# A change to a kernel

A Trainium2 kernel in raw Bass. Each change is traced through the code before it is run; then its result is given, and at the end why.

## The inputs

From the reference program:

~~~python
D_MODEL = 1024
BATCH = 1
SEQ = 256
DEPTH = 2
GRID_W = 64
CTX_LEN = 256
N_MIXERS = 3
D_FF = 2816
N_MOD = 9
EPS = 1e-6
SSD_D_INNER = 2 * D_MODEL
SSD_HEAD_DIM = 64
SSD_N_HEADS = SSD_D_INNER // SSD_HEAD_DIM
SSD_N_GROUPS = 4
SSD_D_STATE = 128
SSD_CONV_W = 5
SSD_CHUNK = 128
SSD_GN = SSD_N_GROUPS * SSD_D_STATE
SSD_CONV_DIM = SSD_D_INNER + 2 * SSD_GN
SSD_IN_DIM = SSD_D_INNER + SSD_CONV_DIM + 2 * SSD_N_HEADS
POOL_WINDOWS = (2, 4, 8, 16)
POOL_GROUPS = 4
POOL_GROUP_DIM = D_MODEL // POOL_GROUPS
HY_ORDER = 2
HY_SHORT_W = 3
HY_EMB_DIM = 33
HY_BANDS = (HY_EMB_DIM - 1) // 2
HY_FILTER_HIDDEN = 64
HY_MAX_DECAY = math.log(1e-2) / 0.3
HY_MIN_DECAY = math.log(1e-2) / 1.5
MIX_WIDTH = 2 * D_MODEL
HEAD_DIM = 128
HGRN_WIDTH = MIX_WIDTH // 2
NSA_WIDTH = MIX_WIDTH - HGRN_WIDTH
HGRN_HEADS = HGRN_WIDTH // HEAD_DIM
NSA_HEADS = NSA_WIDTH // HEAD_DIM
NSA_KV_GROUPS = 2
NSA_HEADS_PER_GROUP = NSA_HEADS // NSA_KV_GROUPS
KV_WIDTH = NSA_KV_GROUPS * HEAD_DIM
def setup_inputs(seed=0):
    out = dict(first_inputs(seed))
    for name, value in second_inputs(seed + 1).items():
        if name != "x":
            out[name + "_2"] = value
    return out
def setup_inputs(seed=0):
    import zlib
    import numpy as np
    out = dict(_drawn_inputs(seed))
    spreads = {}
    factors = {'pool_b': 3.416, 'cmp_pos_k_2': 8.0, 'cmp_b1_k_2': 64.0, 'cmp_b1_v_2': 8.0}
    for name, (base, spread) in spreads.items():
        noise = np.random.default_rng([zlib.crc32(name.encode()), seed]).standard_normal(out[name].shape)
        drawn = base * np.exp(spread * noise) if base else spread * noise
        out[name] = __import__('jax').numpy.asarray(drawn.astype(out[name].dtype))
    for name, factor in factors.items():
        out[name] = (out[name] * factor).astype(out[name].dtype)
    return out
~~~

## The kernel

This version passes the check below. Parts that the changes do not touch are left out, as marked.

~~~python
from contextlib import ExitStack
import numpy as np
import concourse.bass as bass
from concourse import mybir
F32 = mybir.dt.float32
F32R = mybir.dt.float32r
U8 = mybir.dt.uint8
ALU = mybir.AluOpType
ACT = mybir.ActivationFunctionType
AX = mybir.AxisListType
P = 128
T = 256
TT = T // P
D = 1024
KB = D // P
# ... lines 16 to 19 left out
EPS = 1e-6
# ... lines 21 to 36 left out
CMP_BLOCK, CMP_STRIDE = 32, 16
NCMP = (T - CMP_BLOCK) // CMP_STRIDE + 1
ROT = 32
# ... lines 40 to 43 left out
ADA_CHUNKS = N_MOD * D // 256
# ... lines 45 to 51 left out
G = {}
_n = 0
for _name, _count in STREAM:
    G[_name] = _n
# ... lines 56 to 58 left out
NORMS = ["ctx_f0", "lat_f0", "ctx_ssd", "lat_ssd", "lat_f1", "l1_f0", "l1_pool", "l1_f1",
         "pre0", "post0", "pre1", "post1"]
N = {name: i for i, name in enumerate(NORMS)}
SPLIT_NORMS = [n for n in NORMS if n not in ("post0", "post1")]
NSP = {name: i for i, name in enumerate(SPLIT_NORMS)}
BY_TOKEN = {"lat_ssd": 3, "lat_f1": 3, "l1_f0": 3, "l1_pool": 3, "l1_f1": 4, "pre0": 2, "post0": 3,
# ... lines 65 to 68 left out
X_STAGES = ["load", "ffn0", "ffn1", "ssd_out", "ffn2", "ffn3", "pool", "ffn4", "final", "out0", "out1"]
XD = {name: 8 * (i + 1) for i, name in enumerate(X_STAGES)}
# ... lines 71 to 87 left out
def shape_constants():
    ident = np.eye(P, dtype=np.float32)
# ... lines 90 to 131 left out
def two_block_kernel(nc, a, out):
    ctx = ExitStack()
    with ctx:
        base = 16512
        KIB = 1024
# ... lines 137 to 149 left out
        u_hi, u_lo = u_hl[:, 0, :, :], u_hl[:, 1, :, :]
        scratch_at = top[0]
        scratch = fixed("scratch", [P, KB, T])
# ... lines 153 to 160 left out
        zero_col = fixed("zero_col", [P, 1])
        root_table = fixed("root_table", [P, 1])
        fold_cols = fixed("fold_cols", [P, KB, 2])
        fold_g = fixed("fold_g", [P, KB])
# ... lines 165 to 171 left out
        def over(name, shape, off, dt=F32):
            assert off + int(np.prod(shape[1:])) * (1 if dt == U8 else 4) <= room, (name, off, room)
            return nc.alloc_sbuf_tensor_at(name, shape, dt, offset=region + off)
# ... lines 175 to 181 left out
        both = streams[:, :, 0:2 * KB * T].rearrange("p s (h k t) -> p s h k t", h=2, k=KB)
# ... lines 183 to 191 left out
        rstd = [over(f"rstd{i}", [P, T], (62 + i) * KIB) for i in range(2)]
# ... lines 193 to 228 left out
        hq = over("hgrn_q", [P, H2, T], 0)
        hb = over("hgrn_b", [P, H2, T], 8 * KIB)
        hk = over("hgrn_k", [P, H2, T], 16 * KIB)
# ... lines 232 to 256 left out
        pt0 = over("pt_keys0", [P, H2, T], 72 * KIB)
        pt1 = over("pt_keys1", [P, H2, P], 80 * KIB)
# ... lines 259 to 264 stand in the diff
        keep_f, keep_b = consts[:, P:2 * P], consts[:, P + T:2 * P + T]
        causal = consts[:, P + 2 * T:2 * P + 2 * T]
# ... lines 267 to 273 left out
        def col(name):
            tile, at, n = ROWS[name]
            return cols[:, tile * P + at:tile * P + at + n]
        bank = [ctx.enter_context(nc.psum_tensor(f"bank{i}", [P, 512], F32)) for i in range(8)]
# ... lines 278 to 285 left out
        lo_done = [ctx.enter_context(nc.semaphore(f"lo_done{i}")) for i in range(SLOTS)]
        ada_in = [ctx.enter_context(nc.semaphore(f"ada_in{i}")) for i in range(ADA_FIRST)]
# ... lines 288 to 294 stand in the diff
             "conv_in", "conv_done", "conv_silu", "turned", "lat_kept", "ctx_kept", "state_done", "state_kept",
             "skip_done", "off_done", "off_added", "cb_done", "cb_kept", "cb_masked", "z_kept", "seg_done", "e_done", "m_done",
             "diag_done", "y_added", "gated", "g_root", "g_norm", "g_turned", "g_hi_kept", "g_ready")
        make("pool_first", "pool_kept", "pool_done", "pool_cols")
        make("proj_kept", "lev_diff", "lev_exp", "lev_ready", "lev_done", "lev_kept", "off_kept", "attn_zero", "lb_diff", "lb_exp",
# ... lines 300 to 306 left out
        S = sem
# ... lines 308 to 315 left out
        FFNS = [("ffn0", 0, 0), ("ffn1", 0, 0), ("ffn2", 0, 1), ("ffn3", 1, 0), ("ffn4", 1, 1)]
# ... lines 317 to 319 left out
        PROJ = ([(1024 + 256 * i, 256, False) for i in range(4)] + [(256 * i, 256, False) for i in range(4)]
                + [(2048 + 256 * i, 256, True) for i in range(4)]
                + [(5120, 256, False), (5376, 256, False), (5632, 256, False), (6144, 256, False),
                   (5888, 256, True), (6400, 256, True)]
# ... lines 324 to 329 stand in the diff
        DIAG_AT, AV_AT = 9, 27
        ROPE_AT = [16, 17, 22, 23, 24, 25]
# ... lines 332 to 334 left out
        row_src = {"ada_b0": a["ada_b"].rearrange("l (r p) -> (l r) p", p=P)[0:P],
# ... lines 336 to 339 left out
                   "pre": a["pre_norm_2"].rearrange("l (k p) -> (l k) p", p=P),
# ... lines 341 to 352 left out
        def _(sp):
            def load(c, src, n, j=0):
# ... lines 355 to 357 left out
                dst = raw[slot][:, 0:n]
                if len(src.shape) == 3:
                    dst = dst.rearrange("p (k n) -> p k n", k=src.shape[1])
                sp.dma_start(dst, src).then_inc(landed[slot], 16)
# ... lines 362 to 424 left out
        def _(pool):
            def load_ada(q, slot, layer):
                src = kxn(a["ada_w"][layer])[:, :, bass.ds((q - layer * ADA_CHUNKS) * 256, 256)]
                pool.dma_start(ada[slot][:, :, :], src).then_inc(ada_in[slot], 16)
            def load_ada_half(pair, half, layer):
                src = kxn(a["ada_w"][layer])[:, 4 * half:4 * half + 4,
# ... lines 431 to 489 left out
            pool.wait_ge(S["x_done"], XD["ssd_out"])
# ... lines 491 to 496 left out
            for l in range(DEPTH):
                pool.wait_ge(S["x_done"], XD["final"] if l == 0 else XD["out0"])
                pool.memset(attn[:, :, :, :], 0.0).then_inc(S["attn_zero"], 1)
                pool.wait_ge(S["scan_done"], l + 1)
                for lev, half in enumerate(LEVELS):
# ... lines 502 to 506 left out
                    pool.tensor_tensor(bv[:, :, 1, :], hv_[:, :, 1, :], ref, ALU.subtract).then_inc(S["lev_diff"], 1)
                    pool.tensor_tensor(bv[:, :, 0, :], ref, hv_[:, :, 0, :], ALU.subtract).then_inc(S["lev_diff"], 1)
                pool.wait_ge(S["av_done"], 4 * (l + 1))
                for kv in range(2):
                    pool.memset(win[kv][:, :, :, NCMP:16], 0.0).then_inc(S["win_made"], 1)
                    for half in range(2):
                        n0 = CMP_STRIDE * half
                        pos = col("pos_v" if kv else "pos_k")[:, CMP_BLOCK * l + n0:CMP_BLOCK * l + n0 + CMP_STRIDE]
                        src = kvc[:, kv, :, :].rearrange("p g (n b) -> p b g n", b=CMP_STRIDE)[:, :, :, half:half + NCMP]
# ... lines 516 to 519 left out
        def _(pe):
# ... lines 521 to 524 left out
            def take(c, j=0):
                pe.wait_ge(lo_done[c % SLOTS], c // SLOTS + 1 + j)
            def norm(name, bk=3):
                n = N[name]
                for k in range(KB):
                    pe.wait_ge(S["squares"], KB * n + k + 1)
# ... lines 531 to 536 stand in the diff
                    pe.wait_ge(S["fold_cols"], 3)
                for k in range(KB):
                    pe.wait_ge(S["squares"], KB * n + k + 1)
                    for tile in range(TT):
                        dst = b[:, 2 * tile:2 * tile + 2] if fold else b[:, tile:tile + 1]
                        m = pe.matmul(dst, scratch[:, k, tile * P:(tile + 1) * P],
# ... lines 543 to 548 stand in the diff
                                  rstd[n % 2][:, tile:tile + 1].to_broadcast([P, P]), ident, start=True, stop=True)
                m.then_inc(S["rstd_spread"], 1)
            def ada_sums(slots, loads, bk, by_half):
                for slot in slots:
                    pe.wait_ge(ada_in[slot], 16 * loads)
                for k in range(KB):
                    for blk in range(4):
# ... lines 556 to 559 left out
                        m = pe.matmul(bank[bk][strip:strip + 32, 0:P], scv[:, k, :], w,
# ... lines 561 to 564 left out
            def ada_turn(pair, bk, at, buf):
                pe.wait_ge(S["ada_rows"], pair + 1)
                pe.transpose(bank[bk][:, at:at + P], ada_rows[buf][:, :], ident).then_inc(S["ada_turned"], 1)
            def ada_turn_one(pair):
                pe.wait_ge(S["ada_done"], pair + 1)
                for blk in range(4):
# ... lines 571 to 597 stand in the diff
                                k == 0, k == KB - 1)
                return m
            def project_tokens(c, bk, n, uh, ul):
                take(c)
                wh, wl = chunk(c, KB, n)
                for tile in range(TT):
                    t = slice(tile * P, (tile + 1) * P)
                    for k in range(KB):
                        m = mm3(bank[bk][:, tile * n:(tile + 1) * n], uh[:, k, t], ul[:, k, t], wh[:, k, :],
                                wl[:, k, :], k == 0, k == KB - 1)
                return m
            def ffn(i, beside=None):
                name, l, s = FFNS[i]
                g = G[name]
                uh, ul = (uc_hi, uc_lo) if i == 0 else (u_hi, u_lo)
                m0 = ADA_FIRST // 2 + (ADA_FFN // 2) * i
                pairs = FP * i
                def hidden(c, bk, u_from=None, j=0, between=None):
                    take(c, j)
                    if u_from is not None:
                        first_products(c, bk, uh, ul, u_from).then_inc(S["chunk_used"], 1)
# ... lines 619 to 627 left out
                    m.then_inc(S["chunk_used"], 1)
# ... lines 629 to 687 left out
            for t in range(ROW_TILES):
                n = P if t < ROW_TILES - 1 else LAST_ROWS
                dst = bank[t // 4][:, (t % 4) * P:(t % 4) * P + n]
# ... lines 691 to 935 left out
            def turn_probs(l, br, n):
# ... lines 937 to 941 left out
                for hh in range(4):
                    h = 4 * half + hh
                    src = (pr0[:, h, :], pr1[:, h, 0:P], pr1[:, h, P:T])[part]
# ... lines 945 to 957 left out
            def compress(l, i):
# ... lines 959 to 961 left out
                if i % 2 == 0:
                    pe.wait_ge(S["proj_kept"], NP_ * l + 29 + kv)
# ... lines 964 to 968 left out
                m.then_inc(S["chunk_used"], 1)
            def sum_parts(l, kv):
                pe.wait_ge(S["cmp_parts"], 2 * l + kv + 1)
                n = 0
                for r in range(2):
                    for s in range(2):
                        m = pe.matmul(bank[5 + kv][:, 256:288], cmp_parts[0:64, kv, r * P:(r + 1) * P],
                                      ident[0:64, 32 * s:32 * s + 32], start=n == 0, stop=n == 3)
                        n += 1
                m.then_inc(S["cmp_summed"], 1)
            def rope(l, r):
                src = ksw[0:ROT, r, :, :] if r < 2 else nq[0:ROT, 2 * (r - 2):2 * (r - 2) + 2, :]
                pe.wait_ge(S["proj_kept"], NP_ * l + (15, 16, 19, 20, 21, 22)[r])
                if r or l:
                    pe.wait_ge(S["rope_done"], 6 * l + r)
# ... lines 984 to 997 stand in the diff
                    if i >= 3:
# ... lines 999 to 1007 stand in the diff
                    if i == DIAG_AT:
                        level(l, -1)
# ... lines 1010 to 1106 left out
                for o in range(4):
                    for kh in range(2):
# ... lines 1109 to 1112 left out
                        if o == 3 and kh == 0:
                            pe.wait_ge(S["squares"], 8 * N[f"post{l}"] + 2)
                        out_chunk(G[f"out{l}"] + 2 * o + kh, o, kh, o % 3, fin_hi, fin_lo)
                norm_by_token(f"post{l}")
            pe.wait_ge(S["x_done"], XD["out1"])
# ... lines 1118 to 1124 left out
        def _(act):
            def hi(c, slot, loads, n=CH, first=False):
                act.wait_ge(landed[slot], 16 * loads)
                if not first:
                    act.wait_ge(S["chunk_used"], c - 2)
                nc.scalar.activation(whi[slot][:, 0:n], raw[slot][:, 0:n], ACT.Copy).then_inc(S["hi_done"], 1)
            def hi_at(c):
                if c < CHUNKS:
                    hi(c, c % SLOTS, c // SLOTS + 1, CHUNK_FLOATS.get(c, CH), c < SLOTS)
            def squares(name, src, ready):
                if name not in ("ctx_f0", "lat_f0", "ctx_ssd"):
                    nc.scalar.activation(root_table[:, :], zero_col[:, :], ACT.Sqrt)
# ... lines 1137 to 1142 stand in the diff
                n = N[name]
                act.wait_ge(S["stat_done"], n + 1)
# ... lines 1145 to 1152 stand in the diff
            def shifted(l, s, v):
                return lambda k: mods[l][:, 8 * 3 * s + k, v:v + 1]
            def ffn(i, beside=None):
                g = G[FFNS[i][0]]
# ... lines 1157 to 1159 left out
                def silu(j, c):
                    act.wait_ge(S["chunk_used"], c + 1)
                    nc.scalar.activation(hs[:, :], bank[0][:, :], ACT.Silu).then_inc(S["silu_done"], 1)
                def h_rounded(j, to=h_hi):
                    act.wait_ge(S["mult_done"], pairs + j)
                    nc.scalar.activation(to[:, :, :].rearrange("p k t -> p (k t)"), hf[:, :], ACT.Copy)\
# ... lines 1166 to 1189 left out
            nc.scalar.activation(scv[:, :, 0], col("c"), ACT.Silu).then_inc(S["silu_c"], 1)
            nc.scalar.activation(scv[:, :, 1], col("c_ctx"), ACT.Silu).then_inc(S["silu_c"], 1)
# ... lines 1192 to 1286 left out
            def group_roots(g0, g1):
                act.wait_ge(S["act_step"], 2 * g1)
                nc.scalar.activation(small[:, 24 + 2 * g0:24 + 2 * g1], small[:, 16 + 2 * g0:16 + 2 * g1], ACT.Sqrt,
                                     bias=EPS, scale=1.0 / 512).then_inc(S["g_root"], 1)
            def g_rounded(u):
                act.wait_ge(S["g_turned"], u + 1)
                for kk in range(2):
                    k = 2 * u + kk
                    nc.scalar.activation(g_hi[:, k, :], bank[G_BANKS[u % 4]][:, kk * T:(kk + 1) * T], ACT.Identity,
                                         scale=col("ssd_norm")[:, k:k + 1], bias=0.0).then_inc(S["g_hi_kept"], 1)
# ... lines 1297 to 1337 left out
            for l in range(DEPTH):
                for i, name in enumerate(("cmp_w2_k_2", "cmp_w2_v_2")):
                    act.dma_start(w2[:, l, i, :], a[name][l]).then_inc(S["w2_in"], 16)
            for g in range(len(WINDOWS)):
                if g < len(WINDOWS) - 1:
                    act.wait_ge(S["pool_first"], g + 1)
                else:
                    act.wait_ge(S["chunk_used"], G["pool"] + 1)
                nc.scalar.activation(pq[:, :, g, :], bank[4 + g][:, :].rearrange("p (t n) -> p t n", t=TT), ACT.Copy)\
                    .then_inc(S["pool_kept"], 1)
            squares("l1_f1", x, after("pool"))
            root("l1_f1")
            rounded("l1_f1", u_hi, shifted(1, 2, 0))
            ffn(4)
# ... lines 1352 to 1358 stand in the diff
                    nc.scalar.activation(r[:, 0:TT], r[:, 12:12 + TT], ACT.Sqrt).then_inc(S["root_done"], 1)
                    act.wait_ge(S["fold_sum"], 3)
                    nc.scalar.activation(r[:, 4:4 + TT], r[:, 16:16 + TT], ACT.Sqrt, bias=EPS, scale=1.0 / D)\
# ... lines 1362 to 1379 stand in the diff
                    if i == 4:
                        act.wait_ge(S["hgrn_step_v"], 3 * l + 1)
                        nc.scalar.activation(scratch[:, :, :], scratch[:, :, :], ACT.Exp).then_inc(S["hgrn_step_a"], 1)
                        act.wait_ge(S["hgrn_step_a"], 3 * l + 1)
                        nc.scalar.activation(qk[:, :, :], scratch[:, :, :], ACT.Ln, bias=1.0)\
                            .then_inc(S["hgrn_step_a"], 1)
                    if i == 5:
                        act.wait_ge(S["hgrn_step_v"], 3 * l + 3)
                        nc.scalar.activation(hk[:, :, :], hk[:, :, :], ACT.Exp).then_inc(S["hgrn_step_a"], 1)
                        if l:
                            nc.scalar.activation(qk[:, :, :], scratch[:, :, :], ACT.Exp).then_inc(S["hgrn_step_a"], 1)
                    if i == 6 and l:
                        act.wait_ge(S["hgrn_step_v"], 3 * l + 4)
                        nc.scalar.activation(scratch[:, :, :], qk[:, :, :], ACT.Ln).then_inc(S["hgrn_step_a"], 1)
# ... lines 1394 to 1398 left out
                    if i == LEVEL_AT(0):
                        act.wait_ge(S["lev_done"], (NL + 1) * l + 2)
                        for b in range(2):
                            nc.scalar.activation(attn_off[:, 4 * b:4 * b + 4, :].rearrange("p h t -> p (h t)"),
                                                 bank[b][:, :], ACT.Copy).then_inc(S["off_kept"], 1)
                    if i == AV_AT:
                        for b in range(4):
                            act.wait_ge(S["av_done"], 4 * l + b + 1)
                            nc.scalar.activation(o_h[:, 2 * b:2 * b + 2, :].rearrange("p h t -> p (h t)"),
                                                 bank[b][:, :], ACT.Copy).then_inc(S["o_kept"], 1)
                            nc.scalar.activation(scratch[:, 2 * b:2 * b + 2, :].rearrange("p h t -> p (h t)"),
                                                 bank[b][:, :], ACT.Square).then_inc(S["o_sq"], 1)
# ... lines 1411 to 1432 left out
                def keep_turned(br, n):
# ... lines 1434 to 1439 left out
                    into = (pt0[:, h0:h0 + 4, 0:P], pt0[:, h0:h0 + 4, P:T], pt1[:, h0:h0 + 4, :])[part]
# ... lines 1441 to 1446 left out
                def hidden_silu(kv):
# ... lines 1448 to 1450 left out
                    nc.scalar.activation(hid[:, :, :].rearrange("p g n -> p (g n)"),
                                         bank[5 + kv][:, 256:288], ACT.Silu,
                                         bias=col("b1_v" if kv else "b1_k")[:, l:l + 1]).then_inc(S["cmp_silu"], 1)
# ... lines 1454 to 1496 left out
                for o in range(4):
                    for kh in range(2):
                        i = 35 + 2 * o + kh
                        if kh:
                            act.wait_ge(S["chunk_used"], c0 + i + 1)
                            nc.scalar.activation(y_out[:, 2 * o:2 * o + 2, :].rearrange("p k t -> p (k t)"),
                                                 bank[o % 3][:, :], ACT.Copy).then_inc(S["out_kept"], 1)
                            for blk in range(2):
                                nc.scalar.activation(scratch[:, 2 * o + blk, :], bank[o % 3][:, blk * T:(blk + 1) * T],
                                                     ACT.Square).then_inc(S["squares"], 1)
# ... lines 1507 to 1509 left out
            for n in (0, 2):
                act.wait_ge(S["x_out_turned"], n + 1)
                nc.scalar.activation(x_out[:, n // 2, 0:512], bank[4 + n][:, :], ACT.Copy).then_inc(S["x_out_kept"], 1)
        @block.vector
        def _(ve):
            steps = [0]
            def step():
                steps[0] += 1
                return steps[0]
# ... lines 1519 to 1523 left out
            def lo_at(c):
                if c < CHUNKS:
                    lo(c, CHUNK_FLOATS.get(c, CH))
            def recip(name):
                n = N[name]
                ve.wait_ge(S["root_done"], n + 1)
                c = slice(0, TT if name in BY_TOKEN else T)
                ve.reciprocal(rstd[n % 2][:, c], rms[n % 2][:, c]).then_inc(S["recip_done"], 1)
            def spread(name):
                if name not in BY_TOKEN:
                    ve.wait_ge(S["recip_done"], N[name] + 1)
                    return rstd[N[name] % 2][:, :]
                ve.wait_ge(S["rstd_spread"], NBT[name] + 1)
                return bank[BY_TOKEN[name]][:, T:2 * T]
            def modulation(l, s, v):
                ve.wait_ge(S["mods_done"], ADA_CHUNKS * l + 4 * (3 * s + 2))
                at = 8 * (3 * s + 1)
                g0 = 8 * (3 * l + s)
# ... lines 1542 to 1554 stand in the diff
                                                dst_hi[:, b, :].bitcast(F32), ALU.add, ALU.subtract)\
# ... lines 1556 to 1561 stand in the diff
            def ada_keep(pair):
                ve.wait_ge(S["ada_turned"], pair + 1)
                ve.tensor_tensor(mods_all[:, bass.ds(4 * pair, 4), :],
                                 bank[3][:, 0:P].rearrange("p (b v) -> p b v", v=32)[:, :, 0:2],
                                 cols[:, bass.ds(4 * pair, 4)].unsqueeze(2).to_broadcast([P, 4, 2]), ALU.add)\
# ... lines 1567 to 1588 left out
            def ffn(i, beside=None):
                name, l, s = FFNS[i]
                g = G[name]
                dst, v = (xc, 1) if i == 0 else (x, 0)
                m0 = ADA_FIRST // 2 + (ADA_FFN // 2) * i
                pairs = FP * i
                def mult(j, used=None, hh=h_hi, hl=h_lo):
                    ve.wait_ge(S["silu_done"], pairs + j)
                    ve.wait_ge(S["chunk_used"], g + 3 * j - 1 if used is None else used)
# ... lines 1598 to 1634 left out
                lo_at(g + 3 * FP + 1)
                ve.wait_ge(S["mods_done"], ADA_CHUNKS * l + 4 * (6 * s + 3))
                at = 8 * (6 * s + 2)
                ve.tensor_scalar(gate[:, :], mods[l][:, at:at + 8, v], 0.5, None, ALU.mult).then_inc(S["dve_step"], 1)
                ve.wait_ge(S["dve_step"], step())
                for b in range(KB):
                    if b < 6:
                        ve.wait_ge(S["y_done"], 3 * i + b // 2 + 1)
                    else:
                        ve.wait_ge(S["chunk_used"], g + 3 * FP)
# ... lines 1645 to 1650 stand in the diff
            ve.tensor_copy(cols[:, 4 * P:4 * P + LAST_ROWS], bank[1][:, 0:LAST_ROWS]).then_inc(S["cols_done"], 1)
            for n in range(8):
                ve.wait_ge(S["x_turned"], n + 1)
                pr = n % 4
                ve.tensor_copy((xc, x)[n // 4][:, 2 * pr:2 * pr + 2, :].rearrange("p k t -> p (k t)"),
                               bank[4 + pr][:, :]).then_inc(S["x_done"], 1)
# ... lines 1657 to 1673 left out
            def masks():
                ve.wait_ge(S["mask_in"], 16)
                ve.tensor_copy(level_mask[:, :, :], mask_in[:, :, :]).then_inc(S["dve_step"], 1)
                step()
                ve.memset(fold_cols[:, :, 0], 1.0).then_inc(S["fold_cols"], 1)
                ve.tensor_tensor(fold_cols[:, :, 1], col("final_g"), col("final_g"), ALU.mult).then_inc(S["fold_cols"], 1)
                ve.tensor_tensor(fold_g[:, :], col("final_g"), col("pre")[:, 0:KB], ALU.mult).then_inc(S["fold_cols"], 1)
                ve.tensor_tensor(lbc[:, 0, :], lg[:, 0, :], lg[:, 1, :], ALU.max).then_inc(S["dve_step"], 1)
# ... lines 1682 to 1686 left out
                ve.tensor_tensor(lbc[:, 0, :], e2[:, 0, :], e2[:, 1, :], ALU.add).then_inc(S["dve_step"], 1)
# ... lines 1688 to 1693 left out
                ve.tensor_tensor(lbc[:, 0, :], e2[:, 0, :], e2[:, 1, :], ALU.add).then_inc(S["dve_step"], 1)
                ve.wait_ge(S["dve_step"], step())
                ve.tensor_tensor(e2[:, 1, :], lbc[:, 0, :], e2[:, 0, :], ALU.subtract).then_inc(S["dve_step"], 1)
                ve.wait_ge(S["dve_step"], step())
                ve.tensor_scalar(e2[:, 1, :], e2[:, 1, :], 0.0, None, ALU.max).then_inc(S["dve_step"], 1)
                ve.wait_ge(S["dve_step"], step())
                ve.tensor_scalar(lbc[:, 0, :], e2[:, 1, :], 2.0 ** -64, None, ALU.max).then_inc(S["dve_step"], 1)
                ve.tensor_scalar(lbc[:, 1, :], e2[:, 1, :], -1.0, 1.0, ALU.mult, ALU.add).then_inc(S["dve_step"], 1)
# ... lines 1702 to 1728 left out
            ve.tensor_scalar(t3, e_, 2.0, None, ALU.add).then_inc(S["dve_step"], 1)
# ... lines 1730 to 1732 left out
            ve.tensor_tensor(z_, e_, t3, ALU.mult).then_inc(S["dve_step"], 1)
            ve.wait_ge(S["dve_step"], step())
            ve.tensor_tensor(z2, z_, z_, ALU.mult).then_inc(S["dve_step"], 1)
            ve.wait_ge(S["dve_step"], step())
            ve.tensor_scalar(pl, z2, 1.0 / 15, None, ALU.mult).then_inc(S["dve_step"], 1)
            for odd in (13, 11, 9, 7, 5, 3):
                ve.wait_ge(S["dve_step"], step())
                ve.scalar_tensor_tensor(pl, pl, 1.0 / odd, z2, ALU.add, ALU.mult).then_inc(S["dve_step"], 1)
            ve.wait_ge(S["dve_step"], step())
            ve.scalar_tensor_tensor(pl, pl, 1.0, z_, ALU.add, ALU.mult).then_inc(S["dve_step"], 1)
            ve.tensor_scalar(t1, v_, 0.0, None, ALU.max).then_inc(S["dve_step"], 1)
# ... lines 1744 to 1746 left out
            ve.scalar_tensor_tensor(dt, pl, 2.0, t1, ALU.mult, ALU.add).then_inc(S["dve_step"], 1)
            ve.wait_ge(S["dve_step"], step())
            ve.tensor_scalar(t1, dt, acol[R, 2:3], -1.0, ALU.mult, ALU.mult).then_inc(S["dve_step"], 1)
# ... lines 1750 to 1756 left out
            ve.tensor_copy(q_rows[RF, :], sum_f[:, 0:T]).then_inc(S["dve_step"], 1)
            ve.memset(acol[RF, 3:4], 0.0).then_inc(S["dve_step"], 1)
            ve.tensor_copy(acol[RB, 3:4], sum_b[:, T - 1:T]).then_inc(S["dve_step"], 1)
# ... lines 1760 to 1771 left out
            def ctx_keep(i):
                xi = i - 4
                src = bank[2][:, :].rearrange("p (t n) -> p t n", t=TT)
# ... lines 1775 to 1792 left out
            def conv(i):
# ... lines 1794 to 1798 left out
                for w in range(CONV_W):
                    if w:
                        ve.wait_ge(S["dve_step"], steps[0])
                    for blk in range(2):
                        acc = cacc[:, blk, 0:ns, :]
                        src = cpad[i % 2][:, blk, 0:ns, w:w + T]
# ... lines 1805 to 1841 left out
                        ve.tensor_tensor(yg, yg, tmp_off[:, (n - 1) % 2, :], ALU.add).then_inc(S["dve_step"], 1)
# ... lines 1843 to 1955 left out
                ve.tensor_tensor(x[:, b, :], x[:, b, :], scratch[:, b, :], ALU.add).then_inc(S["x_done"], 1)
# ... lines 1957 to 1960 left out
            def folded_recip():
                n = N["pre0"]
                r, b = rms[n % 2], bank[BY_TOKEN["pre0"]][:, 0:2 * TT].rearrange("p (t s) -> p t s", s=2)
                ve.wait_ge(S["stat_done"], n + 1)
                ve.tensor_scalar(r[:, 8:8 + TT], b[:, :, 0], EPS / D, EPS * EPS, ALU.mult, ALU.add)\
                    .then_inc(S["fold_sum"], 1)
                ve.wait_ge(S["fold_sum"], 1)
                ve.scalar_tensor_tensor(r[:, 12:12 + TT], b[:, :, 1], 1.0 / D, r[:, 8:8 + TT], ALU.mult, ALU.add)\
                    .then_inc(S["fold_sum"], 1)
                ve.tensor_copy(r[:, 16:16 + TT], b[:, :, 0]).then_inc(S["fold_sum"], 1)
                recip("pre0")
                ve.wait_ge(S["final_root"], 1)
                ve.reciprocal(rstd[n % 2][:, 4:4 + TT], r[:, 4:4 + TT]).then_inc(S["final_recip"], 1)
            def final_x():
                ve.wait_ge(S["final_spread"], 1)
                for k in range(KB):
                    ve.scalar_tensor_tensor(x[:, k, :], bank[3][:, 0:T], col("final_g")[:, k:k + 1], x[:, k, :],
                                            ALU.mult, ALU.mult).then_inc(S["x_done"], 1)
            def softmax_scale(l, total, w, gate_):
                ve.tensor_scalar(w, total, 1e-30, None, ALU.max).then_inc(S["dve_step"], 1)
# ... lines 1981 to 1983 left out
                ve.wait_ge(S["proj_kept"], NP_ * l + 23)
                ve.tensor_tensor(w, w, gate_, ALU.mult).then_inc(S["dve_step"], 1)
# ... lines 1986 to 1988 left out
            def rope(t, sin, cos, ps, shape):
                tmp = rtmp[:, 0:shape[1], 0:shape[2]]
                ve.tensor_tensor(tmp, ps, sin.unsqueeze(1).to_broadcast(shape), ALU.mult).then_inc(S["dve_step"], 1)
                ve.tensor_tensor(t, t, cos.unsqueeze(1).to_broadcast(shape), ALU.mult).then_inc(S["dve_step"], 1)
# ... lines 1993 to 1995 left out
            def keep_level(l, i):
# ... lines 1997 to 2001 left out
                for b in range(4):
                    ve.copy_predicated(flat[:, 4 * b:4 * b + 4, :],
# ... lines 2004 to 2021 stand in the diff
                        if i == LEVEL_AT(lev) + 1:
                            keep_level(l, lev)
                    for lev in range(NL):
                        if i == LEVEL_AT(lev) - 1:
                            bv = halves((qk, scratch)[lev % 2], LEVELS[lev])
                            ve.wait_ge(S["lev_exp"], NL * l + lev + 1)
                            ve.wait_ge(S["proj_kept"], kept + 8)
                            ve.tensor_tensor(bv[:, :, 1, :], bv[:, :, 1, :], halves(hq, LEVELS[lev])[:, :, 1, :], ALU.mult)
                            ve.tensor_tensor(bv[:, :, 0, :], bv[:, :, 0, :], halves(hk, LEVELS[lev])[:, :, 0, :], ALU.mult)\
                                .then_inc(S["lev_ready"], 1)
                    if i == NP_ - 1:
                        ve.wait_ge(S["proj_kept"], kept + 27)
# ... lines 2034 to 2046 left out
                    if i == 4:
                        ve.wait_ge(S["proj_kept"], kept + 4)
                        ve.scalar_tensor_tensor(scratch[:, :, :], hk[:, :, :], -1.0, hk[:, :, :], ALU.mult, ALU.min)\
                            .then_inc(S["hgrn_step_v"], 1)
                    if i == 5:
                        ve.wait_ge(S["hgrn_step_a"], aa + 2)
                        ve.scalar_tensor_tensor(scratch[:, :, :], hk[:, :, :], 0.0, qk[:, :, :], ALU.min, ALU.subtract)\
                            .then_inc(S["hgrn_step_v"], 1)
                        ve.wait_ge(S["hgrn_step_v"], va + 2)
                        ve.tensor_tensor(hk[:, :, :], scratch[:, :, :], hk[:, :, :], ALU.subtract)\
                            .then_inc(S["hgrn_step_v"], 1)
                    if i == 6 and l:
                        ve.wait_ge(S["hgrn_step_a"], aa + 4)
# ... lines 2060 to 2107 left out
                def keep_turned(br, n):
# ... lines 2109 to 2114 left out
                    into = (pt0[:, h0:h0 + 4, 0:P], pt0[:, h0:h0 + 4, P:T], pt1[:, h0:h0 + 4, :])[part]
# ... lines 2116 to 2135 left out
                ve.tensor_reduce(c_max, sc, AX.X, ALU.max).then_inc(S["dve_step"], 1)
                ve.wait_ge(S["dve_step"], step())
                ve.tensor_scalar(c_max, c_max, -1e20, None, ALU.max).then_inc(S["dve_step"], 1)
# ... lines 2139 to 2143 left out
                ve.tensor_reduce(c_sum, pc, AX.X, ALU.add).then_inc(S["dve_step"], 1)
# ... lines 2145 to 2173 left out
                for hp in range(4):
                    hs2 = slice(2 * hp, 2 * hp + 2)
                    ve.wait_ge(S["fin_hi_done"], 8 * l + 4 + hp + 1)
                    ve.tensor_tensor(fin_lo[:, H2 + 2 * hp:H2 + 2 * hp + 2, :], scratch[:, hs2, :],
                                     fin_hi[:, H2 + 2 * hp:H2 + 2 * hp + 2, :].bitcast(F32), ALU.subtract)\
                        .then_inc(S["fin_done"], 1)
                for i in range(35, 42):
                    lo_at(c0 + i + 3)
                recip(f"post{l}")
                n = N[f"post{l}"]
                r = spread(f"post{l}")
                for k in range(KB + 1):
                    if k < KB:
                        ve.scalar_tensor_tensor(scratch[:, k, :], r, col("post")[:, 8 * l + k:8 * l + k + 1],
                                                y_out[:, k, :], ALU.mult, ALU.mult).then_inc(S["scaled"], 1)
                    if k:
# ... lines 2190 to 2195 stand in the diff
_INS = ("x", "c", "ctx", "c_ctx", "ada_w", "ada_b", "norm_g", "ffn_w_gate", "ffn_w_up", "ffn_w_down", "ssd_w_in",
        "ssd_conv_w", "ssd_conv_b", "ssd_a_log", "ssd_dt_bias", "ssd_d", "ssd_norm_g", "ssd_w_out", "pool_w", "pool_b",
        "pool_scale", "final_g", "pre_norm_2", "post_norm_2", "w_in_2", "hgrn_lb_logits_2", "hgrn_out_norm_2",
# ... lines 2199 to 2214 left out
~~~

## The check

Each version is built for the chip and then run in the instruction-level simulator with its race detector on. The run must end, and the outputs must be finite and agree with the reference within bounds. A version can fail by a data race, a semaphore race, a deadlock, NaN or inf, wrong values, a read of memory that it has not written, or a refusal by the build. The simulator fills memory that was never written with NaN and refuses most reads of bytes that still belong to an earlier tile.

## Change 1, to the kernel above

~~~diff
--- before.py
+++ after.py
@@ -259,6 +259,9 @@
         ptc = over("pt_cmp", [P, H2, T], 16 * KIB)
         prc = over("p_cmp", [P, TT, H2, 16], 84 * KIB)
         y_out = over("y_out", [P, KB, T], 72 * KIB)
+        ax_hl = over("ax_hl", [P, 2, KB, T], 32 * KIB, F32R)
+        ax_hi, ax_lo = ax_hl[:, 0, :, :], ax_hl[:, 1, :, :]
+        late_rstd = over("late_rstd", [P, T], 71 * KIB)
         x_out = over("x_out", [P, TT, D], 24 * KIB)
         ident = consts[:, 0:P]
         rtmp = consts[0:ROT, P:P + 2 * T].rearrange("p (g t) -> p g t", t=T)
@@ -288,7 +291,7 @@
         make("hi_done", "chunk_used",
              "ada_half", "ada_done", "ada_rows", "ada_acc", "ada_turned", "mods_done", "silu_c",
              "cols_turned", "cols_done", "x_turned", "x_done",
-             "squares", "stat_done", "root_done", "fold_cols", "fold_sum", "final_root", "final_recip", "final_spread", "recip_done", "rstd_spread", "scaled", "u_hi_done", "u_done",
+             "squares", "stat_done", "root_done", "fold_cols", "fold_sum", "final_root", "final_recip", "final_spread", "recip_done", "rstd_spread", "ax_hi_done", "ax_done", "scaled", "u_hi_done", "u_done",
              "silu_done", "mult_done", "h_hi_done", "h_done", "y_done",
              "dve_step", "act_step")
         make("dt_taken", "dt_exp", "dt_cols", "tok_turned", "tok_done", "q_stored",
@@ -324,6 +327,7 @@
                 + [(4096 + 256 * i, 256, False) for i in range(4)] + [(6656, 24, True)]
                 + [(3072 + 256 * i, 256, False) for i in range(4)] + [(6680 + 256 * i, 256, False) for i in range(4)])
         NP_ = len(PROJ)
+        LATE = 4
         TURNS = [(0, 0), (0, 1), (1, 0), (2, 0), (1, 1), (2, 1)]
         NL = len(LEVELS)
         LEVEL_AT = lambda i: 11 + 2 * i
@@ -531,6 +535,9 @@
                     m = pe.matmul(bank[bk][:, 0:T], ones[:, :], scratch[:, k, :], start=k == 0, stop=k == KB - 1)
                 m.then_inc(S["stat_done"], 1)
             def norm_by_token(name):
+                token_stat(name)
+                token_spread(name)
+            def token_stat(name):
                 n, b = N[name], bank[BY_TOKEN[name]]
                 fold = name == "pre0"
                 if fold:
@@ -543,6 +550,8 @@
                                       fold_cols[:, k, :] if fold else ones[:, 0:1],
                                       start=k == 0 and tile == 0, stop=k == KB - 1, skip_group_check=True)
                 m.then_inc(S["stat_done"], 1)
+            def token_spread(name):
+                n, b = N[name], bank[BY_TOKEN[name]]
                 pe.wait_ge(S["recip_done"], n + 1)
                 for tile in range(TT):
                     m = pe.matmul(b[:, T + tile * P:T + (tile + 1) * P],
@@ -571,27 +580,29 @@
                     m = pe.matmul(bank[3][:, blk:blk + 1], ada_acc[:, blk * P:(blk + 1) * P], ones[:, 0:1],
                                   start=True, stop=True)
                 m.then_inc(S["ada_turned"], 1)
-            def first_products(c, bk, uh, ul, u_from):
+            def first_products(c, bk, uh, ul, u_from, hi_kept="u_hi_done", kept="u_done"):
                 wh, wl = chunk(c, KB, 256)
                 for k in range(KB):
-                    pe.wait_ge(S["u_hi_done"], u_from + k + 1)
+                    pe.wait_ge(S[hi_kept], u_from + k + 1)
                     for blk in range(2):
                         f = slice(blk * P, (blk + 1) * P)
                         o = bank[bk][:, blk * T:(blk + 1) * T]
                         pe.matmul(o, wh[:, k, f], uh[:, k, :], start=k == 0 and blk == 0, stop=False,
                                   skip_group_check=True)
                         pe.matmul(o, wl[:, k, f], uh[:, k, :], start=False, stop=False, skip_group_check=True)
-                    pe.wait_ge(S["u_done"], u_from + k + 1)
+                    pe.wait_ge(S[kept], u_from + k + 1)
                     for blk in range(2):
                         m = pe.matmul(bank[bk][:, blk * T:(blk + 1) * T], wh[:, k, blk * P:(blk + 1) * P], ul[:, k, :],
                                       start=False, stop=k == KB - 1, skip_group_check=True)
                 return m
-            def project(c, bk, uh, ul, u_from=None):
+            def project(c, bk, uh, ul, u_from=None, between=None):
                 take(c)
                 if u_from is not None:
                     return first_products(c, bk, uh, ul, u_from)
                 wh, wl = chunk(c, KB, 256)
                 for blk in range(2):
+                    if blk and between:
+                        between()
                     f = slice(blk * P, (blk + 1) * P)
                     for k in range(KB):
                         m = mm3(bank[bk][:, blk * T:(blk + 1) * T], wh[:, k, f], wl[:, k, f], uh[:, k, :], ul[:, k, :],
@@ -984,14 +995,15 @@
                 pe.matmul(bank[7][0:ROT, :], rot, src, start=True, stop=True).then_inc(S["roped"], 1)
             pe.wait_ge(S["w2_in"], 64)
             for l in range(DEPTH):
-                norm_by_token(f"pre{l}")
-                if l == 0:
-                    pe.wait_ge(S["final_recip"], 1)
-                    for tile in range(TT):
-                        m = pe.matmul(bank[3][:, tile * P:(tile + 1) * P],
-                                      rstd[N["pre0"] % 2][:, 4 + tile:5 + tile].to_broadcast([P, P]), ident,
-                                      start=True, stop=True)
-                    m.then_inc(S["final_spread"], 1)
+                def spread_late():
+                    token_spread(f"pre{l}")
+                    if l == 0:
+                        pe.wait_ge(S["final_recip"], 1)
+                        for tile in range(TT):
+                            m = pe.matmul(bank[3][:, tile * P:(tile + 1) * P],
+                                          rstd[N["pre0"] % 2][:, 4 + tile:5 + tile].to_broadcast([P, P]), ident,
+                                          start=True, stop=True)
+                        m.then_inc(S["final_spread"], 1)
                 g = G[f"proj{l}"]
                 kept = NP_ * l
                 for i, (_c, n, tok) in enumerate(PROJ):
@@ -999,9 +1011,16 @@
                         pe.wait_ge(S["proj_kept"], kept + i - 2)
                     if tok:
                         m = project_tokens(g + i, 4 + i % 3, n, u_hi, u_lo)
+                    elif i == 0:
+                        take(g)
+                        m = first_products(g, 4, ax_hi, ax_lo, 8 * l, "ax_hi_done", "ax_done")
+                    elif i < LATE:
+                        m = project(g + i, 4 + i % 3, ax_hi, ax_lo, None, spread_late if i == 1 else None)
                     else:
-                        m = project(g + i, 4 + i % 3, u_hi, u_lo, None if i else 8 * NSP[f"pre{l}"])
+                        m = project(g + i, 4 + i % 3, u_hi, u_lo, 8 * NSP[f"pre{l}"] if i == LATE else None)
                     m.then_inc(S["chunk_used"], 1)
+                    if i == 0:
+                        token_stat(f"pre{l}")
                     for lev in range(len(LEVELS)):
                         if i == LEVEL_AT(lev):
                             level(l, lev)
@@ -1137,6 +1156,14 @@
                 for k in range(KB):
                     act.wait_ge(S["x_done"], ready(k))
                     nc.scalar.activation(scratch[:, k, :], src[:, k, :], ACT.Square).then_inc(S["squares"], 1)
+            def squares_and_parts(l, ready):
+                nc.scalar.activation(root_table[:, :], zero_col[:, :], ACT.Sqrt)
+                g = col("pre")[:, 8 * l:8 * l + 8] if l else fold_g
+                for k in range(KB):
+                    act.wait_ge(S["x_done"], ready(k))
+                    nc.scalar.activation(ax_hi[:, k, :], x[:, k, :], ACT.Identity, scale=g[:, k:k + 1], bias=0.0)\
+                        .then_inc(S["ax_hi_done"], 1)
+                    nc.scalar.activation(scratch[:, k, :], x[:, k, :], ACT.Square).then_inc(S["squares"], 1)
             def after(stage):
                 return lambda k: XD[stage] - KB + k + 1
             def root(name, bk=3):
@@ -1145,8 +1172,8 @@
                 c = slice(0, TT if name in BY_TOKEN else T)
                 nc.scalar.activation(rms[n % 2][:, c], bank[BY_TOKEN.get(name, bk)][:, c], ACT.Sqrt, bias=EPS, scale=1.0 / D)\
                     .then_inc(S["root_done"], 1)
-            def rounded(name, dst, shift):
-                for k in range(KB):
+            def rounded(name, dst, shift, ks=range(KB)):
+                for k in ks:
                     act.wait_ge(S["scaled"], 8 * NSC[name] + k + 1)
                     nc.scalar.activation(dst[:, k, :], scratch[:, k, :], ACT.Identity, bias=shift(k))\
                         .then_inc(S["u_hi_done"], 1)
@@ -1352,7 +1379,9 @@
             def pairs_of(t, n=256):
                 return t[:, 0:TT * n].rearrange("p (t n) -> p t n", t=TT)
             for l in range(DEPTH):
-                squares(f"pre{l}", x, after("ffn4" if l == 0 else "out0"))
+                squares_and_parts(l, after("ffn4" if l == 0 else "out0"))
+                c0 = G[f"proj{l}"]
+                hi_at(c0 + 2)
                 if l == 0:
                     r = rms[N["pre0"] % 2]
                     act.wait_ge(S["fold_sum"], 2)
@@ -1362,18 +1391,22 @@
                         .then_inc(S["final_root"], 1)
                 else:
                     root(f"pre{l}")
-                rounded(f"pre{l}", u_hi, lambda k: zero_col[:, 0:1])
-                c0 = G[f"proj{l}"]
-                hi_at(c0 + 2)
-                dst = ([(hk[:, 2 * i:2 * i + 2, :], ACT.Copy) for i in range(4)]
-                       + [(hq[:, 2 * i:2 * i + 2, :], ACT.Copy) for i in range(4)]
+                hi_at(c0 + 3)
+                rounded(f"pre{l}", u_hi, lambda k: zero_col[:, 0:1], range(0, KB // 2))
+                hi_at(c0 + 4)
+                rounded(f"pre{l}", u_hi, lambda k: zero_col[:, 0:1], range(KB // 2, KB))
+                hi_at(c0 + 5)
+                hi_at(c0 + 6)
+                dst = ([None] * LATE + [(hq[:, 2 * i:2 * i + 2, :], ACT.Copy) for i in range(4)]
                        + [(hv[:, :, 256 * i:256 * i + 256], ACT.Copy) for i in range(4)]
                        + [(kvc[:, i, :, :], ACT.Copy) for i in range(2)] + [(ksw[:, i, :, :], ACT.Copy) for i in range(2)]
                        + [(vsw[:, i, :, :], ACT.Copy) for i in range(2)]
                        + [(nq[:, 2 * i:2 * i + 2, :], ACT.Copy) for i in range(4)] + [(gates[:, :, :], ACT.Sigmoid)]
                        + [(szh[:, 2 * i:2 * i + 2, :], ACT.Silu) for i in range(4)]
                        + [(snz[:, 2 * i:2 * i + 2, :], ACT.Silu) for i in range(4)])
-                for i, (into, fn) in enumerate(dst):
+                act.wait_ge(S["proj_kept"], NP_ * l + LATE)
+                for i in range(LATE, NP_):
+                    into, fn = dst[i]
                     act.wait_ge(S["chunk_used"], c0 + i + 1)
                     nc.scalar.activation(into, pairs_of(bank[4 + i % 3], PROJ[i][1]), fn).then_inc(S["proj_kept"], 1)
                     hi_at(c0 + i + 3)
@@ -1542,13 +1575,13 @@
                 ve.scalar_tensor_tensor(mod_a[:, :], mods[l][:, at:at + 8, v], 1.0, col("norm_g")[:, g0:g0 + 8],
                                         ALU.add, ALU.mult).then_inc(S["dve_step"], 1)
                 ve.wait_ge(S["dve_step"], step())
-            def apply(name, src, scale, shift, dst_hi, dst_lo):
+            def apply(name, src, scale, shift, dst_hi, dst_lo, k0=0, k1=KB):
                 r = spread(name)
-                for k in range(KB + 1):
-                    if k < KB:
+                for k in range(k0, k1 + 1):
+                    if k < k1:
                         ve.scalar_tensor_tensor(scratch[:, k, :], r, scale[:, k:k + 1], src[:, k, :],
                                                 ALU.mult, ALU.mult).then_inc(S["scaled"], 1)
-                    if k:
+                    if k > k0:
                         b = k - 1
                         ve.wait_ge(S["u_hi_done"], 8 * NSP[name] + k)
                         ve.scalar_tensor_tensor(dst_lo[:, b, :], scratch[:, b, :], shift(b),
@@ -1556,6 +1589,11 @@
                             .then_inc(S["u_done"], 1)
             def shifted(l, s, v):
                 return lambda k: mods[l][:, 8 * 3 * s + k, v:v + 1]
+            def part_rest(l, k):
+                g = col("pre")[:, 8 * l:8 * l + 8] if l else fold_g
+                ve.wait_ge(S["ax_hi_done"], 8 * l + k + 1)
+                ve.scalar_tensor_tensor(ax_lo[:, k, :], x[:, k, :], g[:, k:k + 1], ax_hi[:, k, :].bitcast(F32),
+                                        ALU.mult, ALU.subtract).then_inc(S["ax_done"], 1)
             def ada_copy(pair, bk, buf):
                 ve.wait_ge(S["ada_done"], pair + 1)
                 ve.tensor_copy(ada_rows[buf][:, :], bank[bk][:, 0:P]).then_inc(S["ada_rows"], 1)
@@ -1645,6 +1683,10 @@
                     ve.scalar_tensor_tensor(dst[:, b, :], bank[4 + b // 2][:, (b % 2) * T:(b % 2 + 1) * T],
                                             gate[:, b:b + 1], dst[:, b, :], ALU.mult, ALU.add)\
                         .then_inc(S["x_done"], 1)
+                    if i == 4 and b:
+                        part_rest(0, b - 1)
+                if i == 4:
+                    part_rest(0, KB - 1)
             ve.wait_ge(S["set_up"], 4)
             ve.wait_ge(S["cols_turned"], ROW_TILES)
             ve.tensor_copy(cols[:, 0:4 * P], bank[0][:, :]).then_inc(S["cols_done"], 1)
@@ -2004,18 +2046,36 @@
                                        level_mask[:, which, :].unsqueeze(1).to_broadcast([P, 4, P]),
                                        bank[b][:, :].rearrange("p (u q) -> p u q", u=4)).then_inc(S["lev_kept"], 1)
             for l in range(DEPTH):
+                c0 = G[f"proj{l}"]
+                kept = NP_ * l
+                va, aa = 3 * l, 3 * l
+                def keep_late(i):
+                    ve.wait_ge(S["chunk_used"], c0 + i + 1)
+                    ve.tensor_tensor(hk[:, 2 * i:2 * i + 2, :], bank[4 + i % 3][:, :].rearrange("p (h t) -> p h t", h=2),
+                                     late_rstd[:, :].unsqueeze(1).to_broadcast([P, 2, T]), ALU.mult).then_inc(S["proj_kept"], 1)
+                def apply_pre(k0, k1):
+                    apply(f"pre{l}", x, col("pre")[:, 8 * l:8 * l + 8] if l else fold_g, lambda k: zero_col[:, 0:1],
+                          u_hi, u_lo, k0, k1)
+                lo_at(c0 + 2)
                 if l == 0:
                     folded_recip()
                 else:
                     recip(f"pre{l}")
-                apply(f"pre{l}", x, col("pre")[:, 8 * l:8 * l + 8] if l else fold_g, lambda k: zero_col[:, 0:1], u_hi, u_lo)
-                c0 = G[f"proj{l}"]
-                kept = NP_ * l
-                va, aa = 3 * l, 3 * l
-                lo_at(c0 + 2)
-                if l == 0:
-                    final_x()
-                for i in range(NP_):
+                ve.tensor_copy(late_rstd[:, :], spread(f"pre{l}")).then_inc(S["dve_step"], 1)
+                ve.wait_ge(S["dve_step"], step())
+                keep_late(0)
+                apply_pre(0, KB // 2)
+                lo_at(c0 + 3)
+                keep_late(1)
+                apply_pre(KB // 2, KB)
+                keep_late(2)
+                lo_at(c0 + 4)
+                keep_late(3)
+                lo_at(c0 + 5)
+                lo_at(c0 + 6)
+                for i in range(LATE, NP_):
+                    if l == 0 and i == 2 * LATE:
+                        final_x()
                     if i == DIAG_AT + 1:
                         keep_level(l, -1)
                     for lev in range(1, NL):
@@ -2190,6 +2250,10 @@
                         ve.wait_ge(S["scaled"], 8 * NSC[f"post{l}"] + k)
                         ve.tensor_tensor(x[:, k - 1, :], x[:, k - 1, :], scratch[:, k - 1, :], ALU.add)\
                             .then_inc(S["x_done"], 1)
+                    if k > 1 and l == 0:
+                        part_rest(1, k - 2)
+                if l == 0:
+                    part_rest(1, KB - 1)
             for n in (1, 3):
                 ve.wait_ge(S["x_out_turned"], n + 1)
                 ve.tensor_copy(x_out[:, n // 2, 512:D], bank[4 + n][:, :]).then_inc(S["x_out_kept"], 1)
~~~

### Trace

1. The diff, in order.
- Buffers: `ax_hl` [P,2,8,256] F32R at 32 KiB (16 KiB, to 48 KiB), `late_rstd` at 71 KiB (1 KiB).
- Semaphores `ax_hi_done` and `ax_done`; constant `LATE = 4`.
- PE: `norm_by_token` splits into `token_stat` and `token_spread`; `first_products` takes semaphore names; `project` takes `between`.
- PE layer loop: the norm no longer runs first. Chunk 0 goes to bank 4 from `ax_*`, then `token_stat`. Chunks 1 to 3 use `ax_*`, with `spread_late` inside chunk 1. Chunk 4 starts on `u_*`.
- ACT: `squares_and_parts` writes `ax_hi` and squares; `rounded` comes in halves; the keeps of chunks 0 to 3 leave ACT.
- VE: `apply` takes a range; `part_rest` writes `ax_lo` inside ffn(4) and at the end of layer 0; `keep_late` scales into `hk`; `final_x` moves to i == 8.

2. Space and overlaps. `ax_hl` lies at 32–48 KiB, `late_rstd` at 71–72 KiB. The visible neighbours include `x_out` at 24–32, `rstd` at 62–64, `hk` at 16–24 and `y_out` at 72–80. None of these overlaps. The ffn and attention buffers inside 32–48 KiB are in lines left out, so their overlap is not judged.

3. `ax` counts. ACT increments `ax_hi_done` 8 times a layer and VE increments `ax_done` 8 times. `part_rest(0, b-1)` runs for b = 1..7, then k = 7 after the loop, giving 8. For layer 1, k = 2..8 gives parts 0..6, then part 7, giving 8. PE waits for `8 * l + k + 1`. The counts agree.

4. Can `part_rest` deadlock? In ffn(4), at b = 1, VE has already issued the x updates for b = 0 and 1, then waits `ax_hi_done >= 1`. ACT needs only the first x_done of the stage. In layer 1, at k = 2, x[0] and x[1] are issued before part 0. This closes. The x bytes that `part_rest` reads are ordered too, because `ax_hi_done` follows an ACT wait on the matching `x_done`.

5. Slot flow for the first chunks. ACT `hi_at(c0+3)` waits `chunk_used >= c0+1`, met by chunk 0. VE `lo_at(c0+3)` comes after `keep_late(0)`, which needs chunk 0 and `rstd_spread`. PE issues `spread_late` in the middle of chunk 1, whose lo half was made during ffn(4) by `lo_at(g + 3 * FP + 1)`. Chunk 2's lo half comes from `lo_at(c0 + 2)`, before `recip`. PE at i = 3 waits `proj_kept >= kept+1` (`keep_late(0)`), and at i = 4 waits for kept+2 (`keep_late(1)`). `keep_late(1)` follows only half of `apply_pre`, and ACT's first `rounded` half serves that. ACT then waits for kept+4 before it keeps chunk 4, while `hi_at` up to c0+6 is already issued. No cycle appears.

6. `proj_kept` has two incrementing engines. VE makes the first four of a layer, and ACT waits `NP_ * l + LATE` before its own. Each value therefore has one meaning.

7. `apply` in halves. For k0 = 4, k runs 4..8; the first remainder is b = 4 with the wait `8*NSP + 5`. ACT's second half `rounded` makes exactly that. This closes.

8. What did the removed leading `norm_by_token("pre0")` order? It made PE wait for all eight squares, each of which follows an `x_done`, before any projection. Without it, which bank does chunk 0 write, and who still reads that bank? The new line is `m = first_products(g, 4, ax_hi, ax_lo, 8 * l, "ax_hi_done", "ax_done")`, bank 4. The VE tail of ffn(4) reads `bank[4 + b // 2][:, (b % 2) * T:(b % 2 + 1) * T]`: b = 0 reads bank 4 columns 0–255, and b = 1 reads bank 4 columns 256–511.

9. Walking the start for l = 0:
- VE b = 0: reads bank 4[0:256], increments `x_done` to `XD["ffn4"] - 7`.
- ACT k = 0: waits for that value (`XD[stage] - KB + k + 1`), writes `ax_hi[:,0]`, increments `ax_hi_done` to 1.
- PE k = 0: waits `ax_hi_done >= 1`, then writes bank 4[0:256] (blk 0, start=True) and, with no further wait, bank 4[256:512] (blk 1). The wait on `ax_done` comes only after both.
- VE b = 1: reads bank 4[256:512]. Its `x_done` increment is the next one, which PE's first four matmuls do not wait for.
The VE read for b = 1 and PE's blk = 1 write share bytes. Even PE's blk = 0 write shares the bank and all quadrants with that read.

10. Does another wait cover it? `take(g)` waits for the lo half of chunk c0. VE calls `lo_at(g + 3 * FP + 1)`, the following chunk, before the b loop, and the new code resumes at `lo_at(c0 + 2)`. The lo half of c0 therefore precedes the b loop and does not order b = 1. `pe.wait_ge(S["w2_in"], 64)` concerns DMAs. `if i >= 3:` does not fire at i = 0. The layer body's shown start holds only the definition of `spread_late`, `g` and `kept`. VE's in-order queue does not help either: completion of b = 0 says nothing about b = 1, which comes later. By the Trainium skill's PSUM page, TensorE writing and VectorE reading one bank × quadrant at once is a `PSUM_COLLISION`, and access must be semaphore-guarded by bank.

11. Other banks. PE's k = 1 hi products wait for `ax_hi_done >= 2`, which follows `x_done` of b = 1, but the k = 0 products are already issued. Chunk 1 (bank 5) and chunk 2 (bank 6) follow chunk 0's k = 7 waits, so all of b = 0..7 are read by then. For l = 1, the out chunks use banks 0–2 and the post norm bank 3, so bank 4 has no reader of this kind. The fault is specific to l = 0.

12. `final_x` at i == 8 reads bank 3 while PE's `level(l, -1)` comes at i = 9. The waits inside `level` are left out, so nothing is claimed.

13. `fold_g` is now read by ACT and inside ffn(4). It is written in `masks()`, whose call site is left out, so this stays open.

14. Weighing. The slot, count and liveness checks close. The unordered pair in bank 4, VE's b = 1 read of ffn4's sum against PE's first k = 0 products of proj0 chunk 0, follows from printed lines alone and has no edge in any schedule. A race detector should report it before any value is compared. If the accesses ran far enough apart the numbers might be right, but the ordering is still missing. The forecast is a data race on PSUM bank 4 at the start of layer 0's projection.

Verdict before the run: it fails with a data race (chance of passing: 7 in 100).

### Result

The version failed with a data race.

~~~text
PsumBankConflict: PSUM bank conflict (core 0): PE WRITE(bank4) and the earlier DVE READ(bank4) both use PSUM bank 4, partitions 0-31, and nothing orders them: the earlier instruction is DVE instruction #1310 and engine PE is only synchronized with DVE instructions through #1309.
Prior Instruction I-15649 : DVE TensorScalarPtr wait:S[y_done]>=13 out=[dt.float32@x_53_set+256:[[2048, 128], [1, 256]]] in=[dt.float32@bank4_set+256:[[512, 128], [1, 256]], dt.float32@gate_61_set+1:[[8, 128], [1, 1]], dt.float32@x_53_set+256:[[2048, 128], [1, 256]]] op0=AluOpType.mult reverse0=False op1=AluOpType.add reverse1=False apply_transpose=False is_tensor_scalar_addr=False is_scalar_tensor_tensor=True is_tensor_tensor_scan=False negate_second_output=False  update:S[x_done]++1
Current Instruction I-6858 :  PE Matmult wait:S[ax_hi_done]>=1 out=[dt.float32@bank4_set:[[512, 128], [1, 256]]] in=[dt.float32r@ax_hl_170_set:[[4096, 128], [1, 256]], dt.float32r@w_hl_52_set:[[12288, 128], [1, 128]]] start_tensor_calc=True stop_tensor_calc=False tile_size=(128, 128) tile_position=(0, 0) 
~~~

## Trying a fix

Steps 8 to 10 found this fault. DVE instruction #1310, with `wait:S[y_done]>=13`, is the b = 1 update in ffn(4), while `S[ax_hi_done]>=1` carries PE only through #1309, b = 0. PE needs `x_done` to reach `XD["ffn4"] - KB + 2` before its first write to bank 4.

~~~diff
--- before.py
+++ after.py
@@ -1014,4 +1014,6 @@
                     elif i == 0:
                         take(g)
+                        if l == 0:
+                            pe.wait_ge(S["x_done"], XD["ffn4"] - KB + 2)
                         m = first_products(g, 4, ax_hi, ax_lo, 8 * l, "ax_hi_done", "ax_done")
                     elif i < LATE:
~~~

The count is 64 - 8 + 2 = 58, so both vector reads of bank 4 finish before PE writes it. Those two updates need only `y_done` 13, already issued by PE, and no part of `ax_hl`, so no cycle forms. Banks 5 to 7 are covered because chunk 0 ends on `ax_done` 8. The remaining risk is a second race that this one hid, above all over the bytes of `ax_hl` at 32 to 48 KiB, whose older users are left out. Chance of passing: 82 in 100.

The patched version passed the check.

The pass confirms that the wait for 58 supplies the missing order and closes no cycle; the patched version was not run on a chip. The patch cures the fault. It gives up only the start of chunk 0's k = 0 products ahead of the b = 1 read, for `l == 0`; the rest of the change stays. The second race that the forecast allowed for did not show.

## Why change 1 failed

The rule that decides the case is the one in the message, and the PSUM page of the Trainium skill agrees: guard by bank × quadrant, whichever columns are used. Before the change, `norm_by_token("pre0")` made PE wait for all eight squares, hence every `x_done`, before any projection. On a chip the run can end with `PSUM_COLLISION` and wrong data if the accesses meet (not run).

The trace in hindsight. Steps 8 to 10 decided it, and they hold. Steps 2, 12 and 13 left doubts on unprinted lines (the 32–48 KiB neighbours, `level`, the call of `masks()`); the patched version keeps that code and passes, so in the simulator none of them fails. The `take(g)` argument in step 10 leaned on the left-out `STREAM`, and the message bears out its result.

To carry over. When a matmul is moved ahead of a norm that waited for a whole stage, check that its remaining waits cover every earlier access by another engine to the PSUM bank and quadrants that it writes. Here one bank holds two blocks, and the first block's semaphore orders only the first of the two reads.
